# A change to a kernel

A Trainium2 kernel in raw Bass. Each change is traced through the code before it is run; then its result is given, and at the end why.

## The inputs

From the reference program:

~~~python
D_MODEL = 1024
BATCH = 1
SEQ = 512
DEPTH = 1
D_MIX = D_MODEL
D_A = D_MIX // 2
D_B = D_MIX - D_A
HEAD_A = 64
G_A = D_A // HEAD_A
HEAD_B = 64
H_B = D_B // HEAD_B
CHUNK = 128
DECAY_RANK = 64
ICLR_RANK = 64
LN_EPS = 1e-5
GN_EPS = 64e-5
ALPHA = (2 * DEPTH) ** 0.25
BETA = (8 * DEPTH) ** -0.25
N_COLS_A = 3 * D_A
N_COLS_B = 4 * D_B + DECAY_RANK + ICLR_RANK
N_COLS = N_COLS_A + N_COLS_B
DEPTH_2 = 2
CTX_LEN = 256
GRID_W = 64
N_MIXERS = 3
E_BRANCH = 2 * D_MODEL
MLA_HEADS = D_MODEL // 64
MLA_NOPE = 128
MLA_ROPE = 64
MLA_V = 128
MLA_WIDTH = MLA_HEADS * MLA_V
MLA_Q_RANK = D_MODEL // 4
MLA_KV_RANK = D_MODEL // 8
MLA_SPLITS = (MLA_Q_RANK, MLA_Q_RANK + MLA_KV_RANK, MLA_Q_RANK + MLA_KV_RANK + MLA_ROPE)
MLA_IN = MLA_Q_RANK + MLA_KV_RANK + MLA_ROPE + MLA_WIDTH
ROPE_BASE = 10000.0
Q_BLOCK = 128
S5_GROUP = 16
S5_GROUPS = E_BRANCH // S5_GROUP
S5_STATE = 64
S5_CHUNK = 128
DT_MIN = 0.001
DT_MAX = 0.1
CONV_WIDTH = 31
CONV_PAD = CONV_WIDTH // 2
def setup_inputs(seed=0):
    out = dict(first_inputs(seed))
    for name, value in second_inputs(seed + 1).items():
        if name != "x":
            out[name + "_2"] = value
    return out
def setup_inputs(seed=0):
    import zlib
    import numpy as np
    out = dict(_drawn_inputs(seed))
    spreads = {}
    factors = {'b_ada': 3.985,
     'ln_v_g': 8.0,
     'ln_v_b': 8.0,
     'b_spatial': 3.405,
     'w_up': 3.04,
     'k_k': 5.125,
     'k_a': 3.3,
     'gn_g': 7.695,
     'gn_b': 8.0,
     'ln_b': 2.761,
     'c_2': 2.767,
     'ctx_2': 8.0,
     'c_ctx_2': 8.0,
     'b_mod_2': 8.0,
     'mla_w_in_2': 2.946,
     'mla_q_norm_2': 8.0,
     'mla_kv_norm_2': 8.0,
     'mla_w_uq_2': 8.0,
     'mla_w_uk_2': 8.0,
     'mla_w_uv_2': 3.115,
     'mla_w_out_2': 3.155,
     's5_w_in_2': 4.412,
     's5_lam_re_2': 64.0,
     's5_lam_im_2': 64.0,
     's5_log_dt_2': 64.0,
     's5_b_re_2': 64.0,
     's5_b_im_2': 64.0,
     's5_c_re_2': 64.0,
     's5_c_im_2': 64.0,
     's5_d_2': 4.871,
     's5_w_glu_2': 4.421,
     's5_b_glu_2': 51.104,
     's5_w_out_2': 4.358}
    for name, (base, spread) in spreads.items():
        noise = np.random.default_rng([zlib.crc32(name.encode()), seed]).standard_normal(out[name].shape)
        drawn = base * np.exp(spread * noise) if base else spread * noise
        out[name] = __import__('jax').numpy.asarray(drawn.astype(out[name].dtype))
    for name, factor in factors.items():
        out[name] = (out[name] * factor).astype(out[name].dtype)
    return out
~~~

## The kernel

This version passes the check below. Parts that the changes do not touch are left out, as marked.

~~~python
import math
from contextlib import ExitStack
import numpy as np
import concourse.bass as bass
from concourse import mybir
ALU = mybir.AluOpType
ACT = mybir.ActivationFunctionType
AX = mybir.AxisListType
F32 = mybir.dt.float32
F32R = mybir.dt.float32r
P = 128
BANK = 512
D = 1024
KD = D // P
T = 512
# ... lines 16 to 18 left out
TT = T // P
D_A = D_B = D // 2
HEAD = 64
NPAIR = D_B // P
CHUNK = 64
NCHUNK = T // CHUNK
W_IN_TILES = 29
IN_ORDER = [*range(4, 8), *range(0, 4), *range(8, W_IN_TILES)]
LEVELS = 5
# ... lines 28 to 35 left out
GROUPS, STATE, GS = 128, 64, 16
PAIRS = GROUPS // 2
STEP = 8
C_LAT, C_CTX = T // STEP, CTX // STEP
# ... lines 40 to 47 stand in the diff
    ("k_a", NPAIR), ("r_k", NPAIR), ("gn_g", NPAIR), ("gn_b", NPAIR), ("ln_g", KD), ("ln_b", KD),
    ("c_2", KD), ("c_ctx_2", KD), ("b_mod_0", 3 * KD), ("b_mod_1", 3 * KD), ("ln_g_20", KD),
# ... lines 50 to 56 left out
def constants():
    r = np.arange(P)
    row, col = r[:, None], r[None, :]
    same = lambda n: row // n == col // n
    masks = {
        "ident": row == col,
# ... lines 63 to 77 stand in the diff
    ang_r = np.floor(pos / 64)[:, None] * inv
    ang_c = (pos % 64)[:, None] * inv
# ... lines 80 to 87 stand in the diff
    s += [("w_mod_0", i, SLOT, ("mod0", i)) for i in range(3 * KD)]
    s += [("w_mod_1", i, SLOT, ("mod1", i)) for i in range(3 * KD)]
# ... lines 90 to 98 left out
class Count:
    def __init__(self, semaphore, table):
        self.semaphore, self.table, self.value = semaphore, table, 0
    def mark(self, *step):
        self.table[step] = (self.semaphore, self.value)
    def up(self, *step):
        self.value += 1
        if step:
            self.mark(*step)
        return self.value
def build(nc, io, known):
    stream = weight_stream()
    slot_of = {key: n for n, (_, _, _, key) in enumerate(stream)}
    memory = ExitStack()
    with memory:
        psum = memory.enter_context(nc.psum_tensor("psum", [P, 8, BANK], F32))
        pe_done = memory.enter_context(nc.semaphore("pe_done"))
        act_done = memory.enter_context(nc.semaphore("act_done"))
        dve_done = memory.enter_context(nc.semaphore("dve_done"))
# ... lines 118 to 120 left out
        pe_count, act_count = Count("pe", steps), Count("act", steps)
        dve_count, pool_count = Count("dve", steps), Count("pool", steps)
        def at(*step):
            who, count = known.get(step, ("pe", 1))
            return done[who], count
        small_loaded = memory.enter_context(nc.semaphore("small_loaded"))
        x_loaded = memory.enter_context(nc.semaphore("x_loaded"))
        ctx_loaded = memory.enter_context(nc.semaphore("ctx_loaded"))
        gmlp_loaded = memory.enter_context(nc.semaphore("gmlp_loaded"))
        stored = memory.enter_context(nc.semaphore("stored"))
        slot_loaded = [memory.enter_context(nc.semaphore(f"slot_loaded_{i}")) for i in range(RING)]
        s5_loaded = [memory.enter_context(nc.semaphore(f"s5_loaded_{i}")) for i in range(4)]
        lam_loaded = memory.enter_context(nc.semaphore("lam_loaded"))
        table_loaded = memory.enter_context(nc.semaphore("table_loaded"))
        lags_moved = [memory.enter_context(nc.semaphore(f"lags_moved_{i}")) for i in range(4)]
# ... lines 136 to 142 stand in the diff
        misc = sb(memory, "misc", [18 * KD])
        ada = misc[:, 0:3 * KD]
        mods = [misc[:, (3 + 6 * i) * KD:(9 + 6 * i) * KD].rearrange("p (i v) -> p i v", v=2) for i in range(2)]
# ... lines 146 to 155 stand in the diff
        def slot(key):
            return ring[:, slot_of[key] % RING, :]
        def tile_w(key, k, width=P):
            return slot(key)[:, k * width:(k + 1) * width]
        def need_slot(e, key):
            n = slot_of[key]
            e.wait_ge(slot_loaded[n % RING], 16 * (n // RING + 1))
        def bank(n, a=0, b=BANK):
            return psum[:, n, a:b]
        def flat(a, b):
            return psum[:, :, :].rearrange("p b n -> p (b n)")[:, a:b]
        def over(ap, n):
            return ap.unsqueeze(1).broadcast_to([P, n, ap.shape[-1]])
        def along(ap, n):
            return ap.unsqueeze(2).broadcast_to([P, ap.shape[-1], n])
        MOD_BATCH = 2 * 3 * KD // (2 * NPAIR)
# ... lines 172 to 202 stand in the diff
            dve.wait_ge(*at("mod2", n, "turned"))
            nc.vector.tensor_tensor(mods[layer][:, a:b, :], bank(bank_no, 0, 2 * MOD_BATCH).rearrange("p (i v) -> p i v", v=2),
                                    along(col(f"b_mod_{layer}")[:, a:b], 2), ALU.add).then_inc(dve_done, 1)
            dve.wait_ge(dve_done, dve_count.up("mod2", n, "added"))
            if b == 3 * KD:
                nc.vector.tensor_scalar(mods[layer][:, KD:2 * KD, :], mods[layer][:, KD:2 * KD, :], 1.0, None,
                                        ALU.add).then_inc(dve_done, 1)
                dve.wait_ge(dve_done, dve_count.up("mod2", n, "added"))
# ... lines 211 to 220 left out
                            ins = nc.tensor.matmul(o, mask("ones"), src[:, k, a:a + n],
                                                   start=(k == 0), stop=(k == KD - 1))
# ... lines 223 to 334 left out
                    ins = nc.tensor.matmul(bank(7, i, i + 1), ada_row[0:1, i * P:(i + 1) * P], mask("ones")[0:1, 0:1],
                                           start=True, stop=True)
# ... lines 337 to 353 left out
        rkvg = sb(first, "rkvg", [16, T])
# ... lines 355 to 368 left out
        in_w_act, _, in_w_pool, in_w_pe = split_weights("in_w", in_w, [("in", m) for m in IN_ORDER[4:]])
# ... lines 370 to 377 left out
        def project_pe(pe):
            values = split_values(h_split)
# ... lines 380 to 502 left out
        def mixing_dve(dve):
            dve.wait_ge(*at("in", "mm", W_IN_TILES - 1))
            for q in range(4):
                dve.wait_ge(*at("mixing", q))
                m3 = mixT[:, q, :].rearrange("p (t c) -> p t c", t=TT)
                nc.vector.tensor_tensor(m3, bank(6 + q % 2).rearrange("p (t c) -> p t c", t=TT),
                                        over(b_sp[:, q, :], TT), ALU.add).then_inc(dve_done, 1)
# ... lines 510 to 512 left out
                dve.wait_ge(*at("silu_g", q))
                nc.vector.tensor_tensor(mixT[:, q, :], mixT[:, q, :], gT[:, q, :], ALU.mult).then_inc(dve_done, 1)
# ... lines 515 to 521 stand in the diff
        g_cm = sb(rw, "g_cm", [T])
        k_cm = sb(rw, "k_cm", [T])
# ... lines 524 to 528 left out
        b_cm = sb(rw, "b_cm", [T])
        be_cm = sb(rw, "be_cm", [T])
# ... lines 531 to 552 stand in the diff
        def rwkv_start_act(act):
            nc.scalar.activation(wdad[0:64, :], wdad[0:64, :], ACT.Tanh).then_inc(act_done, 1)
            act.wait_ge(act_done, act_count.up("tanh_wd"))
        def rwkv_prep_pe(pe, q):
            if q == 0:
                pe.wait_ge(*at("tanh_wd"))
# ... lines 559 to 588 stand in the diff
                ins.then_inc(pe_done, 1)
                pe_count.up("rw", q, "turned", tt)
        def rwkv_prep_act(act, q):
# ... lines 592 to 594 left out
            nc.scalar.activation(a_cm[:, :], bank(0), ACT.Sigmoid, bias=col("w0", q)).then_inc(act_done, 1)
# ... lines 596 to 616 left out
        def rwkv_prep_dve(dve, q):
            v = nc.vector
            r_, k_, v_ = rkvg[:, q, :], rkvg[:, 4 + q, :], rkvg[:, 8 + q, :]
# ... lines 620 to 656 left out
            v.tensor_tensor(b_cm[:, :], b_rate[:, :], k_cm[:, :], ALU.mult).then_inc(dve_done, 1)
# ... lines 658 to 660 left out
            v.tensor_tensor(k_cm[:, :], k_new[:, :], k_cm[:, :], ALU.mult).then_inc(dve_done, 1)
            dve.wait_ge(dve_done, dve_count.up())
            v.tensor_tensor(ke_cm[:, :], k_new[:, :], ke_cm[:, :], ALU.mult).then_inc(dve_done, 1)
# ... lines 664 to 789 stand in the diff
                nc.scalar.activation(unit["AKV", e][:, :, :], tt4(bank(4 * e, 0, 256)), ACT.Copy).then_inc(act_done, 1)
                act.wait_ge(act_done, act_count.up("rw", q, "AKV_copied", e))
            for e in range(2):
                act.wait_ge(*at("rw", q, "W", e))
# ... lines 794 to 801 stand in the diff
                    pool.wait_ge(*at("rw", q, "AT_copied", e))
                    if level > 2:
                        pool.wait_ge(*at("rw", q, ("U", level - 2), e))
                    elif q > 0:
                        pool.wait_ge(*at("rw", q - 1, "unit_mm"))
                    nc.gpsimd.tensor_tensor(unit["AL", e][:, level % 2, :, :], unit["AT", e][:, :, :],
                                            over(mask(f"level{level}"), TT), ALU.mult).then_inc(pool_done, 1)
                    pool.wait_ge(pool_done, pool_count.up("rw", q, ("AL", level), e))
        def rwkv_unit_dve(dve, q):
            v = nc.vector
# ... lines 812 to 839 stand in the diff
                for e in range(2):
                    b = 4 * e
# ... lines 842 to 877 stand in the diff
                pe_count.up("gn", q, "sum")
                pe.wait_ge(*at("gn", q, "sq"))
                nc.tensor.matmul(bank(2 * (q % 2) + 1), mask("block_ones"), tmp[:, :], start=True, stop=True).then_inc(pe_done, 1)
                pe_count.up("gn", q, "ss")
        def group_norm_act(act):
            for q in range(NPAIR):
                act.wait_ge(*at("gn", q, "ss"))
                nc.scalar.activation(kk[:, :], bank(2 * (q % 2) + 1), ACT.Sqrt, bias=eps[:, 1:2], scale=1.0 / HEAD).then_inc(act_done, 1)
                act.wait_ge(act_done, act_count.up("gn", q, "std"))
            for q in range(NPAIR):
# ... lines 888 to 894 stand in the diff
                dve.wait_ge(*at("gn", q, "sum"))
                v.scalar_tensor_tensor(out=y, in0=bank(2 * (q % 2)), scalar=-1.0 / HEAD, in1=y, op0=ALU.mult, op1=ALU.add).then_inc(dve_done, 1)
# ... lines 897 to 917 left out
        mix_w_act, _, mix_w_pool, mix_w_pe = split_weights("out_w", out_w, [("out", m) for m in range(KD)])
        stat = sb(o1, "stat", [2, T])
        def out_pe(pe):
            values = split_values(mix_split)
# ... lines 922 to 1012 left out
                        ins = nc.tensor.matmul(o, mask("ones"), sq3[:, 0, a:a + n], start=True, stop=True)
# ... lines 1014 to 1020 left out
                            ins = nc.tensor.matmul(o, mask("ones"), (sq3[:, 1, a:a + n], h2q[:, a:a + n])[i],
                                                   start=(i == 0), stop=(i == 1))
# ... lines 1023 to 1027 left out
                    nc.tensor.matmul(bank(6), mask("dup"), q_pos[:, 0, :], start=True, stop=True).then_inc(pe_done, 1)
# ... lines 1029 to 1135 left out
        def mla_in_act(act):
            for m in range(20):
                act.wait_ge(*at("mla_in", "mm", m))
                src = both(2 * (m % 3))
# ... lines 1140 to 1202 left out
        def head_pe(pe, h):
            mm = nc.tensor.matmul
            def scores(u):
# ... lines 1206 to 1212 left out
                cs, rp = queries(h, u)
# ... lines 1214 to 1230 left out
            def values(hh):
                pe.wait_ge(*at("pt", UNITS * hh + 5))
                if hh + 1 < HEADS:
                    pe.wait_ge(*at("q_raw", hh + 1))
                for o, pt, kt in ((both(0)[:, 0:CTX], pt_ctx, 2), (bank(1), pt_lat, 6)):
                    for k in range(kt):
                        ins = mm(o, ckv_tm[:, k, :], pt[:, k, :], start=(k == 0), stop=(k == kt - 1))
                ins.then_inc(pe_done, 1)
                pe_count.up("values", hh)
# ... lines 1240 to 1439 left out
        TILE_PAIRS = PAIRS // KE
        TPD = 2 * TILE_PAIRS
        bc = sb(s5, "bc", [4, TPD, GS])
        b_bar = sb(s5, "b_bar", [2, 2, TPD, GS])
# ... lines 1444 to 1447 left out
        table = sb(s5, "table", [2, 2, TPD, C_ALL])
# ... lines 1449 to 1451 left out
        lag_m = sb(s5, "lag_m", [2, 2 * TILE_PAIRS, P])
        y_tm = sb(s5, "y_tm", [STEP, P])
# ... lines 1454 to 1460 stand in the diff
        def s5_start_dve(dve):
            v = nc.vector
            for k in range(KD):
                v.tensor_scalar(h3[:, k, :, 0:C_CTX], ctxT[:, k, :].rearrange("p (c s) -> p s c", s=STEP),
                                mods[1][:, KD + k, 0:1], mods[1][:, k, 0:1], ALU.mult, ALU.add).then_inc(dve_done, 1)
# ... lines 1466 to 1470 left out
            v.tensor_tensor(eye[0:2 * GS, :], mask("ident")[0:2 * GS, 0:GS], mask("ident")[0:2 * GS, GS:2 * GS],
                            ALU.add).then_inc(dve_done, 1)
# ... lines 1473 to 1490 left out
        def b_pow_pool(pool, m):
# ... lines 1492 to 1497 left out
            part = pool_tmp[:, :].rearrange("p (t s i) -> p t s i", t=TILE_PAIRS, s=STEP)
# ... lines 1499 to 1509 left out
        def c_pow_dve(dve, m, i):
# ... lines 1511 to 1518 left out
            part = dve_tmp[:, :].rearrange("p (t s i) -> p t s i", t=TPD, s=n)
# ... lines 1520 to 1576 left out
        def u_act(act, m, hf):
# ... lines 1578 to 1582 left out
            src = psum[0:C_ALL, hf, :].rearrange("p (s g i) -> p g s i", s=4, i=GS)
# ... lines 1584 to 1613 left out
        def lags_dve(dve, m):
            if m >= KE:
                return
            rows = slice(0, 2 * GS)
            for hf in range(2):
# ... lines 1619 to 1621 left out
                src = psum[rows, 4, :].rearrange("p (g n) -> p g n", g=2)[:, :, 0:240]
# ... lines 1623 to 1633 left out
        def turn_pe(pe, n):
# ... lines 1635 to 1652 left out
            for e in range(2):
                src = u_tm[0:C_ALL, m % 2, 2 * pair + e, :, :].rearrange("p s i -> p (s i)")
                ins = nc.tensor.transpose(bank(3, e * C_ALL, (e + 1) * C_ALL), src, mask("ident")[0:C_ALL, 0:C_ALL])
            ins.then_inc(pe_done, 1)
            pe_count.up("s5", "u_turned", n)
        def turn_act(act, n):
# ... lines 1659 to 1668 left out
            src = bank(3, 0, 2 * C_ALL).rearrange("p (e c) -> p e c", e=2)
# ... lines 1670 to 1749 left out
                ins = nc.tensor.transpose(bank(2, s * C_LAT, (s + 1) * C_LAT), y_tm[0:C_LAT, s, :], mask("ident")[0:C_LAT, 0:C_LAT])
# ... lines 1751 to 1851 left out
        w_act, w_dve, _, w_pe = split_weights("glu_w", w_split, glu_keys)
        out_w_act, out_w_dve, _, out_w_pe = split_weights("s5_out_w", w_split, [("s5_out", i) for i in range(2 * KD)])
# ... lines 1854 to 1938 left out
        def output_sync(sp):
            for k in range(KD):
                sp.wait_ge(*at("ln3", "out", k))
                sp.dma_start(io["out"][:, k, :], z3[:, k, :]).then_inc(stored, 16)
            sp.wait_ge(stored, 16 * KD)
# ... lines 1944 to 1950 stand in the diff
                if n == 8:
                    sp.dma_start(lnv[:, :, :], io["lnv"].partition_broadcast(P)).then_inc(gmlp_loaded, 16)
                    sp.dma_start(w_sp[:, :, :], io["w_sp"]).then_inc(gmlp_loaded, 16)
                    for e2 in range(2):
                        sp.dma_start(b_sp[64 * e2:64 * e2 + 64, :, :], io["b_sp"][e2].partition_broadcast(64)).then_inc(gmlp_loaded, 16)
# ... lines 1956 to 1992 left out
        def _(pe):
# ... lines 1994 to 2019 left out
        def _(act):
# ... lines 2021 to 2047 left out
        def _(dve):
# ... lines 2049 to 2080 left out
        def _(pool):
# ... lines 2082 to 2105 left out
    return np.concatenate([w, b, a, d, c], axis=-1)
# ... lines 2107 to 2152 left out
OUT_SHAPE = (P, KD, T)
def program(nc, shapes, known):
    io = {name: nc.dram_tensor(f"in_{name}", shape, F32, kind="ExternalInput").ap() for name, shape in shapes.items()}
    io["lags"] = nc.dram_tensor("lags", (2, GS, 8, 240), F32, kind="Internal").ap()
    io["out"] = nc.dram_tensor("outT", OUT_SHAPE, F32, kind="ExternalOutput").ap()
# ... lines 2158 to 2169 left out
~~~

## The check

Each version is built for the chip and then run in the instruction-level simulator with its race detector on. The run must end, and the outputs must be finite and agree with the reference within bounds. A version can fail by a data race, a semaphore race, a deadlock, NaN or inf, wrong values, a read of memory that it has not written, or a refusal by the build. The simulator fills memory that was never written with NaN and refuses most reads of bytes that still belong to an earlier tile.

## Change 1, to the kernel above

~~~diff
--- before.py
+++ after.py
@@ -40,8 +40,9 @@
 C_ALL = C_CTX + C_LAT
 SLOT = KD * P
 RING = 6
-MASKS = ["ident", "ones", "block_ones", "dup", "diag2_lower", "diag2_upper", "incl_upper",
-         "strict_upper", "level1", "level2", "level3", "level4", "level5"]
+MASKS = ["ident", "ones", "block_ones", "dup"]
+CHUNK_MASKS = ["diag2_lower", "diag2_upper", "incl_upper", "strict_upper",
+               "level1", "level2", "level3", "level4", "level5"]
 TABLES = {"reset": T, "rope": T}
 COLUMNS = [
     ("c", KD), ("b_ada", 3 * KD), ("mu_b", 17), ("w0", NPAIR), ("a0", NPAIR), ("k_k", NPAIR),
@@ -63,15 +64,17 @@
         "ones": np.ones((P, P)),
         "block_ones": same(64),
         "dup": row % 64 == col % 64,
-        "diag2_lower": same(2) & (col < row),
-        "diag2_upper": same(2) & (row < col),
-        "incl_upper": same(CHUNK) & (row <= col),
-        "strict_upper": same(CHUNK) & (row < col),
     }
+    t, u = row % CHUNK, np.arange(CHUNK)[None, :]
+    near = lambda n: t // n == u // n
+    masks["diag2_lower"] = near(2) & (u < t)
+    masks["diag2_upper"] = near(2) & (t < u)
+    masks["incl_upper"] = t <= u
+    masks["strict_upper"] = t < u
     for level in range(1, LEVELS + 1):
         n = 2 ** level
-        masks[f"level{level}"] = same(2 * n) & (row // n < col // n)
-    out = {k: np.asarray(masks[k], np.float32) for k in MASKS}
+        masks[f"level{level}"] = near(2 * n) & (t // n < u // n)
+    out = {k: np.asarray(masks[k], np.float32) for k in MASKS + CHUNK_MASKS}
     out["reset"] = np.tile((np.arange(T) % CHUNK != 0).astype(np.float32), (P, 1))
     pos = np.arange(T, dtype=np.float32)
     inv = (np.float32(10000.0) ** (-np.arange(16, dtype=np.float32) / np.float32(16))).astype(np.float32)
@@ -80,8 +83,11 @@
     ang = np.concatenate([ang_r, ang_r, ang_c, ang_c], axis=-1).astype(np.float32)
     sign = np.repeat(np.array([-1, 1, -1, 1], np.float32), 16)
     out["rope"] = np.concatenate([np.cos(ang).T, (np.sin(ang) * sign).T]).astype(np.float32)
-    return np.ascontiguousarray(np.concatenate([out[k] for k in MASKS + list(TABLES)], axis=1))
-N_CONST = len(MASKS) * P + sum(TABLES.values())
+    return np.ascontiguousarray(np.concatenate([out[k] for k in MASKS + CHUNK_MASKS + list(TABLES)], axis=1))
+N_MASKS = len(MASKS) * P + len(CHUNK_MASKS) * CHUNK
+N_CONST = N_MASKS + sum(TABLES.values())
+N_LAGS, N_B_BAR = 2 * 8 * 240 // 2, 2 * 8 * GS
+CONST_ROOM = max(N_CONST, len(MASKS) * P + N_LAGS + N_B_BAR)
 def weight_stream():
     s = [("w_ada", i, SLOT, ("ada", i)) for i in range(3 * KD)]
     s += [("w_in", i, SLOT, ("in", i)) for i in IN_ORDER]
@@ -136,7 +142,7 @@
         def sb(stack, name, shape):
             return stack.enter_context(nc.sbuf_tensor(name, [P] + shape, F32))
         ring = sb(memory, "ring", [RING, SLOT])
-        const = sb(memory, "const", [N_CONST])
+        const = sb(memory, "const", [CONST_ROOM])
         cols = sb(memory, "cols", [N_COLUMNS])
         xT = sb(memory, "xT", [KD, T])
         eps = sb(memory, "eps", [4])
@@ -146,10 +152,13 @@
         vec2 = misc[:, 15 * KD:17 * KD].rearrange("p (i v) -> p i v", v=2)
         silu_c = misc[:, 17 * KD:18 * KD].unsqueeze(2)
         def mask(name):
+            if name in CHUNK_MASKS:
+                n = len(MASKS) * P + CHUNK_MASKS.index(name) * CHUNK
+                return const[:, n:n + CHUNK]
             n = MASKS.index(name)
             return const[:, n * P:(n + 1) * P]
-        reset = const[:, len(MASKS) * P:len(MASKS) * P + T]
-        rope = const[:, len(MASKS) * P + T:len(MASKS) * P + 2 * T]
+        reset = const[:, N_MASKS:N_MASKS + T]
+        rope = const[:, N_MASKS + T:N_MASKS + 2 * T]
         def col(name, i=None):
             a, n = COLUMN_AT[name]
             return cols[:, a:a + n] if i is None else cols[:, a + i:a + i + 1]
@@ -172,31 +181,17 @@
         def mod_batch(n):
             layer, first_tile = divmod(n * MOD_BATCH, 3 * KD)
             return layer, range(first_tile, first_tile + MOD_BATCH)
-        def mod2_place(n, j):
-            return psum[0:2, 7 - n % 2 - j // 4, (j % 4) * P:(j % 4 + 1) * P]
-        def mod2_pe(pe, n, a, b):
+        def mod2_pe(pe, n, bank_no, a, b):
             layer, batch = mod_batch(n)
             for j in range(a, b):
                 key = (f"mod{layer}", batch[j])
                 need_slot(pe, key)
                 for k in range(KD):
-                    ins = nc.tensor.matmul(mod2_place(n, j), vec2[:, k, :], tile_w(key, k), start=(k == 0), stop=(k == KD - 1))
+                    ins = nc.tensor.matmul(bank(bank_no, 2 * j, 2 * j + 2), tile_w(key, k), vec2[:, k, :],
+                                           start=(k == 0), stop=(k == KD - 1))
                 ins.then_inc(pe_done, 1)
                 pe_count.up("free", slot_of[key])
-                pe_count.mark("mod2", n, "row", j)
-        def mod2_rows_dve(dve, n):
-            for a, b in ((0, 4), (4, MOD_BATCH)):
-                dve.wait_ge(*at("mod2", n, "row", MOD_BATCH - 1))
-                nc.vector.tensor_copy(mod_row[0:2, n % 2, a * P:b * P],
-                                      psum[0:2, 7 - n % 2 - a // 4, 0:(b - a) * P]).then_inc(dve_done, 1)
-                dve.wait_ge(dve_done, dve_count.up("mod2", n, "rows"))
-        def mod2_turn_pe(pe, n, b):
-            pe.wait_ge(*at("mod2", n, "rows"))
-            for j in range(MOD_BATCH):
-                ins = nc.tensor.matmul(bank(b, 2 * j, 2 * j + 2), mod_row[0:2, n % 2, j * P:(j + 1) * P],
-                                       mask("ident")[0:2, 0:2], start=True, stop=True)
-            ins.then_inc(pe_done, 1)
-            pe_count.up("mod2", n, "turned")
+                pe_count.mark("mod2", n, "turned")
         def mod2_dve(dve, n, bank_no):
             layer, batch = mod_batch(n)
             a, b = batch[0], batch[-1] + 1
@@ -515,7 +510,6 @@
                 dve.wait_ge(dve_done, dve_count.up("mixT", q))
         gm.close()
         rw = ExitStack()
-        mod_row = sb(rw, "mod_row", [2, MOD_BATCH * P])
         up = sb(rw, "up", [D_B])
         kscale = sb(rw, "kscale", [2, NPAIR])
         a_cm = sb(rw, "a_cm", [T])
@@ -531,22 +525,26 @@
         tm = sb(rw, "tm", [TT, 4, P])
         unit = {}
         for e in range(2):
-            for name in ("Z", "ZT", "AT", "U", "RBT", "RKT", "AKT", "W"):
-                unit[name, e] = sb(rw, f"{name}_{e}", [TT, P])
-            unit["AL", e] = sb(rw, f"AL_{e}", [2, TT, P])
+            for name in ("Z", "ZT", "AT", "U", "RBT", "RKT", "AKT"):
+                unit[name, e] = sb(rw, f"{name}_{e}", [TT, CHUNK])
+            unit["W", e] = sb(rw, f"W_{e}", [TT, P])
+            unit["AL", e] = sb(rw, f"AL_{e}", [2, TT, CHUNK])
             unit["AKV", e] = sb(rw, f"AKV_{e}", [TT, HEAD])
         r_read = sb(rw, "r_read", [T])
-        carry = sb(rw, "carry", [NCHUNK, P])
+        decay_eye = sb(rw, "decay_eye", [NCHUNK, HEAD])
+        carry = sb(rw, "carry", [NCHUNK, HEAD])
         inject = sb(rw, "inject", [NCHUNK, HEAD])
-        states = sb(rw, "states", [NCHUNK, P])
+        states = sb(rw, "states", [NCHUNK, HEAD])
         def half(e):
             return slice(64 * e, 64 * e + 64)
         def tt4(ap):
             return ap.rearrange("p (t c) -> p t c", t=TT)
+        def blocks(b):
+            return tt4(bank(b, 0, TT * CHUNK))
+        def by_parity(ap, odd):
+            return ap.rearrange("p (t o c) -> p t o c", o=2, c=CHUNK)[:, :, odd, :]
         def rwkv_start_dve(dve):
             nc.vector.tensor_scalar(kscale[:, 0, :], col("k_a"), -1.0, 1.0, ALU.mult, ALU.add).then_inc(dve_done, 1)
-            dve.wait_ge(dve_done, dve_count.up())
-            nc.vector.memset(carry[:, :, :], 0.0).then_inc(dve_done, 1)
             dve.wait_ge(dve_done, dve_count.up())
             nc.vector.memset(states[:, :, :], 0.0).then_inc(dve_done, 1)
             dve.wait_ge(dve_done, dve_count.up("states_zero"))
@@ -559,30 +557,26 @@
                 pe.wait_ge(gmlp_loaded, 16 * 6)
             cs = slice(q * P, (q + 1) * P)
             if q > 0:
-                pe.wait_ge(*at("mod2", 2 * q - 2, "added"))
+                pe.wait_ge(*at("mod2", 2 * q - 1, "added"))
                 pe.wait_ge(*at("rw", q - 1, "y_copied"))
                 pe.wait_ge(*at("rw", q - 1, "state_added", NCHUNK - 1))
             nc.tensor.matmul(bank(0), up[0:64, cs], wdad[0:64, :], start=True, stop=True).then_inc(pe_done, 1)
             pe_count.up("rw", q, "w_raw")
             nc.tensor.matmul(bank(1), up[64:128, cs], wdad[64:128, :], start=True, stop=True).then_inc(pe_done, 1)
             pe_count.up("rw", q, "a_raw")
-            if q > 0:
-                mod2_turn_pe(pe, 2 * q - 1, 4)
-            mod2_pe(pe, 2 * q, 0, 1)
+            mod2_pe(pe, 2 * q, 7, 0, 1)
             pe.wait_ge(*at("rw", q, "k_sq"))
             nc.tensor.matmul(bank(2), mask("block_ones"), tmp[:, :], start=True, stop=True).then_inc(pe_done, 1)
             pe_count.up("rw", q, "k_ss")
-            mod2_pe(pe, 2 * q, 1, MOD_BATCH - 1)
+            mod2_pe(pe, 2 * q, 7, 1, MOD_BATCH - 1)
             pe.wait_ge(*at("rw", q, "rk"))
             nc.tensor.matmul(bank(3), mask("block_ones"), tmp[:, :], start=True, stop=True).then_inc(pe_done, 1)
             pe_count.up("rw", q, "rk_sum")
-            mod2_pe(pe, 2 * q, MOD_BATCH - 1, MOD_BATCH)
+            mod2_pe(pe, 2 * q, 7, MOD_BATCH - 1, MOD_BATCH)
             pe.wait_ge(*at("rw", q, "operands"))
             for tt in range(TT):
-                if tt == 0 and q > 0:
-                    pe.wait_ge(*at("mod2", 2 * q - 1, "added"))
-                if tt == 2:
-                    pe.wait_ge(*at("mod2", 2 * q, "rows"))
+                if tt == TT - 1:
+                    pe.wait_ge(*at("mod2", 2 * q, "added"))
                 ts = slice(tt * P, (tt + 1) * P)
                 for n, src in enumerate((a_cm[:, ts], be_cm[:, ts], ke_cm[:, ts], rkvg[:, 8 + q, ts])):
                     ins = nc.tensor.transpose(bank(4 + tt, n * P, (n + 1) * P), src, mask("ident"))
@@ -664,126 +658,142 @@
             dve.wait_ge(dve_done, dve_count.up())
             v.tensor_tensor(r_, r_, g_cm[:, :], ALU.mult).then_inc(dve_done, 1)
             dve.wait_ge(dve_done, dve_count.up("rw", q, "operands"))
-            if q > 0:
-                mod2_dve(dve, 2 * q - 1, 4)
+            mod2_dve(dve, 2 * q, 7)
             dve.wait_ge(*at("rw", q, "rk_sum"))
             v.tensor_tensor(k_, bank(3), v_, ALU.mult).then_inc(dve_done, 1)
             dve.wait_ge(dve_done, dve_count.up("rw", q, "bonus"))
-            mod2_rows_dve(dve, 2 * q)
         def rwkv_unit_pe(pe, q):
             r_ = rkvg[:, q, :]
             mm = nc.tensor.matmul
-            def products(e, b, lhs, rhs, name, *waits):
+            def products(b, lhs, rhs, name, *waits):
+                for w in waits:
+                    pe.wait_ge(*at(*w))
+                for c in range(NCHUNK):
+                    tt, odd = divmod(c, 2)
+                    cs = slice(c * CHUNK, (c + 1) * CHUNK)
+                    for e in range(2):
+                        ins = mm(psum[half(odd), 4 * e + b, tt * CHUNK:(tt + 1) * CHUNK], lhs[half(e), cs], rhs[half(e), cs],
+                                 start=True, stop=True)
+                ins.then_inc(pe_done, 1)
+                pe_count.up("rw", q, name)
+            def turns(e, b, lhs, rhs, name, *waits):
                 for w in waits:
                     pe.wait_ge(*at(*w))
                 for tt in range(TT):
-                    ts = slice(tt * P, (tt + 1) * P)
-                    ins = mm(bank(b, tt * P, (tt + 1) * P), lhs[half(e), ts], rhs[half(e), ts], start=True, stop=True)
-                ins.then_inc(pe_done, 1)
-                pe_count.up("rw", q, name, e)
-            def turns(e, b, lhs, rhs, name, *waits, out=None, width=P):
-                for w in waits:
-                    pe.wait_ge(*at(*w))
-                for tt in range(TT):
-                    o = bank(b, tt * width, (tt + 1) * width) if out is None else out(tt)
-                    ins = mm(o, lhs(tt), rhs(tt), start=True, stop=True)
+                    for odd in range(2):
+                        ins = mm(psum[half(odd), b, tt * CHUNK:(tt + 1) * CHUNK], lhs(half(odd), tt), rhs(half(odd), tt),
+                                 start=True, stop=True)
                 ins.then_inc(pe_done, 1)
                 pe_count.up("rw", q, name, e)
             pe.wait_ge(*at("rw", q, "bonus"))
             pe.wait_ge(*at("rw", q, "tm", TT - 1))
-            for e in range(2):
-                b = 4 * e
-                products(e, b + 0, a_cm, b_cm, "A")
-                products(e, b + 1, b_cm, a_cm, "AT")
-                products(e, b + 2, b_cm, r_, "RBT")
-                products(e, b + 3, k_cm, r_, "RKT")
-            for e in range(2):
-                products(e, 4 * e, k_cm, a_cm, "AKT", ("rw", q, "Z0", e))
+            products(0, a_cm, b_cm, "A")
+            products(1, b_cm, a_cm, "AT")
+            products(2, b_cm, r_, "RBT")
+            products(3, k_cm, r_, "RKT")
+            products(0, k_cm, a_cm, "AKT", ("rw", q, "Z0", 0), ("rw", q, "Z0", 1))
             for level in range(1, LEVELS + 1):
                 last = level == LEVELS
                 for e in range(2):
                     b = 4 * e
-                    Z, ZT, U = unit["Z", e], unit["ZT", e], unit["U", e]
-                    AL = unit["AL", e]
+                    Z, AL = unit["Z", e], unit["AL", e]
                     pe.wait_ge(*at("rw", q, "AT_copied", e))
-                    turns(e, b + 1, lambda tt: AL[:, level % 2, tt, :], lambda tt: Z[:, tt, :], ("U", level),
+                    turns(e, b + 1, lambda h, tt: AL[h, level % 2, tt, :], lambda h, tt: Z[h, tt, :], ("U", level),
                           ("rw", q, ("AL", level), e), ("rw", q, ("Z", level - 1), e))
                 for e in range(2):
                     b = 4 * e
-                    Z, ZT, U = unit["Z", e], unit["ZT", e], unit["U", e]
+                    ZT, U = unit["ZT", e], unit["U", e]
                     waits = [("rw", q, ("U_copied", level), e), ("rw", q, ("ZT", level - 1), e)]
                     if level == 1:
                         waits += [("rw", q, "RBT_masked", e), ("rw", q, "RKT_masked", e)]
                     if not last:
-                        turns(e, b + 2, lambda tt: ZT[:, tt, :], lambda tt: U[:, tt, :], ("dZ", level), *waits)
-                    turns(e, b + 3, lambda tt: U[:, tt, :], lambda tt: ZT[:, tt, :], ("dZT", level), *waits)
-            vt = lambda tt, e: tm[:, tt, 3, half(e)]
+                        turns(e, b + 2, lambda h, tt: ZT[h, tt, :], lambda h, tt: U[h, tt, :], ("dZ", level), *waits)
+                    turns(e, b + 3, lambda h, tt: U[h, tt, :], lambda h, tt: ZT[h, tt, :], ("dZT", level), *waits)
             for e in range(2):
-                turns(e, 4 * e, lambda tt: unit["AKT", e][:, tt, :], lambda tt: vt(tt, e), "AKV",
-                      ("rw", q, "AKT_masked", e), width=HEAD)
+                AKT = unit["AKT", e]
+                turns(e, 4 * e, lambda h, tt: AKT[h, tt, :], lambda h, tt: tm[h, tt, 3, half(e)], "AKV",
+                      ("rw", q, "AKT_masked", e))
             for e in range(2):
                 b = 4 * e + 1
-                ZT = unit["ZT", e]
+                ZT, AKV = unit["ZT", e], unit["AKV", e]
                 pe.wait_ge(*at("rw", q, "AKV_copied", e))
                 pe.wait_ge(*at("rw", q, ("ZT", LEVELS), e))
                 for tt in range(TT):
-                    mm(bank(b, tt * P, tt * P + HEAD), ZT[:, tt, :], tm[:, tt, 0, half(e)], start=True, stop=True)
-                    ins = mm(bank(b, tt * P + HEAD, (tt + 1) * P), ZT[:, tt, :], unit["AKV", e][:, tt, :],
-                             start=True, stop=True)
+                    for part in range(2):
+                        for odd in range(2):
+                            h = half(odd)
+                            src = tm[h, tt, 0, half(e)] if part == 0 else AKV[h, tt, :]
+                            ins = mm(psum[h, b, tt * P + part * HEAD:tt * P + (part + 1) * HEAD], ZT[h, tt, :], src,
+                                     start=True, stop=True)
                 ins.then_inc(pe_done, 1)
                 pe_count.up("rw", q, "W", e)
             for e in range(2):
                 W, RBT, RKT = unit["W", e], unit["RBT", e], unit["RKT", e]
-                turns(e, 2, lambda tt: W[:, tt, 0:HEAD], lambda tt: RBT[:, tt, :], "r_read",
-                      ("rw", q, "W_copied", e), ("rw", q, ("Z", LEVELS - 1), 0), ("rw", q, ("Z", LEVELS - 1), 1),
-                      out=lambda tt: psum[half(e), 2, tt * P:(tt + 1) * P])
+                if e == 0:
+                    pe.wait_ge(*at("rw", q, ("Z", LEVELS - 1), 0))
+                    pe.wait_ge(*at("rw", q, ("Z", LEVELS - 1), 1))
+                pe.wait_ge(*at("rw", q, "W_copied", e))
                 for tt in range(TT):
-                    o = psum[half(e), 3, tt * P:(tt + 1) * P]
-                    mm(o, W[:, tt, HEAD:P], RBT[:, tt, :], start=(tt == 0), stop=False, skip_group_check=True)
-                    mm(o, vt(tt, e), RKT[:, tt, :], start=False, stop=False, skip_group_check=True)
-                for odd in range(2):
-                    rows = half(odd)
-                    for tt in range(TT):
+                    for odd in range(2):
+                        h = half(odd)
+                        ins = mm(psum[half(e), 2 + 4 * odd, tt * CHUNK:(tt + 1) * CHUNK], W[h, tt, 0:HEAD], RBT[h, tt, :],
+                                 start=True, stop=True)
+                ins.then_inc(pe_done, 1)
+                pe_count.up("rw", q, "r_read", e)
+                for tt in range(TT):
+                    for part in range(2):
+                        for odd in range(2):
+                            h = half(odd)
+                            lhs, rhs = ((W[h, tt, HEAD:P], RBT[h, tt, :]), (tm[h, tt, 3, half(e)], RKT[h, tt, :]))[part]
+                            mm(psum[half(e), 3 + 4 * odd, tt * CHUNK:(tt + 1) * CHUNK], lhs, rhs,
+                               start=(tt == 0 and part == 0), stop=False, skip_group_check=True)
+                for tt in range(TT):
+                    for odd in range(2):
+                        rows = half(odd)
                         o = psum[half(e), 4 * odd, tt * HEAD:(tt + 1) * HEAD]
                         mm(o, W[rows, tt, 0:HEAD], tm[rows, tt, 1, half(e)], start=True, stop=True)
-                        o = psum[half(e), 4 * odd, 256 + tt * HEAD:256 + (tt + 1) * HEAD]
-                        mm(o, tm[rows, tt, 1, half(e)], W[rows, tt, HEAD:P], start=True, stop=False)
-                        ins = mm(o, tm[rows, tt, 2, half(e)], tm[rows, tt, 3, half(e)], start=False, stop=True)
+                    for part in range(2):
+                        for odd in range(2):
+                            rows = half(odd)
+                            o = psum[half(e), 4 * odd, 256 + tt * HEAD:256 + (tt + 1) * HEAD]
+                            lhs, rhs = ((tm[rows, tt, 1, half(e)], W[rows, tt, HEAD:P]),
+                                        (tm[rows, tt, 2, half(e)], tm[rows, tt, 3, half(e)]))[part]
+                            ins = mm(o, lhs, rhs, start=(part == 0), stop=(part == 1))
                 ins.then_inc(pe_done, 1)
                 pe_count.up("rw", q, "chunks", e)
             pe_count.mark("rw", q, "unit_mm")
             for c in range(NCHUNK):
+                tt, odd = divmod(c, 2)
+                cs = slice(c * CHUNK, (c + 1) * CHUNK)
                 if c > 0:
                     pe.wait_ge(*at("rw", q, "state_added", c))
                 else:
                     pe.wait_ge(*at("states_zero"))
                     pe.wait_ge(*at("rw", q, "r_read_copied"))
-                ins = mm(bank(3, c * CHUNK, (c + 1) * CHUNK), states[:, c, :], r_read[:, c * CHUNK:(c + 1) * CHUNK],
-                         start=False, stop=(c == NCHUNK - 1), skip_group_check=True)
+                for e in range(2):
+                    ins = mm(psum[half(e), 3 + 4 * odd, tt * CHUNK:(tt + 1) * CHUNK], states[half(e), c, :], r_read[half(e), cs],
+                             start=False, stop=(tt == TT - 1), skip_group_check=True)
                 if c == NCHUNK - 1:
                     ins.then_inc(pe_done, 1)
                     pe_count.up("rw", q, "y")
                 if c < NCHUNK - 1:
-                    pe.wait_ge(*at("rw", q, "carry", c))
-                    o = bank(7, c * HEAD, (c + 1) * HEAD)
+                    pe.wait_ge(*at("rw", q, "carry"))
                     for e in range(2):
-                        ins = mm(o, carry[:, c, :], states[:, c, e * HEAD:(e + 1) * HEAD],
-                                 start=(e == 0), stop=(e == 1))
+                        ins = mm(psum[half(e), 5, c * HEAD:(c + 1) * HEAD], carry[half(e), c, :], states[half(e), c, :],
+                                 start=True, stop=True)
                     ins.then_inc(pe_done, 1)
                     pe_count.up("rw", q, "state_mm", c)
                 if c < MOD_BATCH:
-                    mod2_pe(pe, 2 * q + 1, c, c + 1)
-                if c == NCHUNK - 2:
-                    mod2_turn_pe(pe, 2 * q, 1)
+                    mod2_pe(pe, 2 * q + 1, 1, c, c + 1)
         def rwkv_unit_act(act, q):
             for e in range(2):
-                act.wait_ge(*at("rw", q, "AT", e))
-                nc.scalar.activation(unit["AT", e][:, :, :], tt4(bank(4 * e + 1)), ACT.Copy).then_inc(act_done, 1)
+                act.wait_ge(*at("rw", q, "AT"))
+                nc.scalar.activation(unit["AT", e][:, :, :], blocks(4 * e + 1), ACT.Copy).then_inc(act_done, 1)
                 act.wait_ge(act_done, act_count.up("rw", q, "AT_copied", e))
             for level in range(1, LEVELS + 1):
                 for e in range(2):
                     act.wait_ge(*at("rw", q, ("U", level), e))
-                    nc.scalar.activation(unit["U", e][:, :, :], tt4(bank(4 * e + 1)), ACT.Copy).then_inc(act_done, 1)
+                    nc.scalar.activation(unit["U", e][:, :, :], blocks(4 * e + 1), ACT.Copy).then_inc(act_done, 1)
                     act.wait_ge(act_done, act_count.up("rw", q, ("U_copied", level), e))
             for e in range(2):
                 act.wait_ge(*at("rw", q, "AKV", e))
@@ -794,8 +804,9 @@
                 nc.scalar.activation(unit["W", e][:, :, :], tt4(bank(4 * e + 1)), ACT.Copy).then_inc(act_done, 1)
                 act.wait_ge(act_done, act_count.up("rw", q, "W_copied", e))
             act.wait_ge(*at("rw", q, "y"))
-            nc.scalar.activation(rkvg[:, q, :], bank(3), ACT.Copy).then_inc(act_done, 1)
-            act.wait_ge(act_done, act_count.up("rw", q, "y_copied"))
+            for odd in range(2):
+                nc.scalar.activation(by_parity(rkvg[:, q, :], odd), blocks(3 + 4 * odd), ACT.Copy).then_inc(act_done, 1)
+                act.wait_ge(act_done, act_count.up("rw", q, "y_copied"))
         def rwkv_unit_pool(pool, q):
             for level in range(1, LEVELS + 1):
                 for e in range(2):
@@ -812,28 +823,28 @@
             for e in range(2):
                 b = 4 * e
                 Z, ZT = unit["Z", e], unit["ZT", e]
-                dve.wait_ge(*at("rw", q, "A", e))
-                v.tensor_tensor(Z[:, :, :], tt4(bank(b)), over(mask("diag2_lower"), TT), ALU.mult).then_inc(dve_done, 1)
-                dve.wait_ge(dve_done, dve_count.up())
-                v.tensor_tensor(Z[:, :, :], Z[:, :, :], over(mask("ident"), TT), ALU.add).then_inc(dve_done, 1)
+                dve.wait_ge(*at("rw", q, "A"))
+                v.tensor_tensor(Z[:, :, :], blocks(b), over(mask("diag2_lower"), TT), ALU.mult).then_inc(dve_done, 1)
+                dve.wait_ge(dve_done, dve_count.up())
+                v.tensor_tensor(Z[:, :, :], Z[:, :, :], over(mask("dup")[:, 0:CHUNK], TT), ALU.add).then_inc(dve_done, 1)
                 dve.wait_ge(dve_done, dve_count.up("rw", q, "Z0", e))
                 dve_count.mark("rw", q, ("Z", 0), e)
                 dve.wait_ge(*at("rw", q, "AT_copied", e))
                 v.tensor_tensor(ZT[:, :, :], unit["AT", e][:, :, :], over(mask("diag2_upper"), TT), ALU.mult).then_inc(dve_done, 1)
                 dve.wait_ge(dve_done, dve_count.up())
-                v.tensor_tensor(ZT[:, :, :], ZT[:, :, :], over(mask("ident"), TT), ALU.add).then_inc(dve_done, 1)
+                v.tensor_tensor(ZT[:, :, :], ZT[:, :, :], over(mask("dup")[:, 0:CHUNK], TT), ALU.add).then_inc(dve_done, 1)
                 dve.wait_ge(dve_done, dve_count.up("rw", q, ("ZT", 0), e))
             for e in range(2):
                 b = 4 * e
-                dve.wait_ge(*at("rw", q, "RKT", e))
-                v.tensor_tensor(unit["RBT", e][:, :, :], tt4(bank(b + 2)), over(mask("incl_upper"), TT),
+                dve.wait_ge(*at("rw", q, "RKT"))
+                v.tensor_tensor(unit["RBT", e][:, :, :], blocks(b + 2), over(mask("incl_upper"), TT),
                                 ALU.mult).then_inc(dve_done, 1)
                 dve.wait_ge(dve_done, dve_count.up("rw", q, "RBT_masked", e))
-                v.tensor_tensor(unit["RKT", e][:, :, :], tt4(bank(b + 3)), over(mask("incl_upper"), TT),
+                v.tensor_tensor(unit["RKT", e][:, :, :], blocks(b + 3), over(mask("incl_upper"), TT),
                                 ALU.mult).then_inc(dve_done, 1)
                 dve.wait_ge(dve_done, dve_count.up("rw", q, "RKT_masked", e))
-                dve.wait_ge(*at("rw", q, "AKT", e))
-                v.tensor_tensor(unit["AKT", e][:, :, :], tt4(bank(b)), over(mask("strict_upper"), TT),
+                dve.wait_ge(*at("rw", q, "AKT"))
+                v.tensor_tensor(unit["AKT", e][:, :, :], blocks(b), over(mask("strict_upper"), TT),
                                 ALU.mult).then_inc(dve_done, 1)
                 dve.wait_ge(dve_done, dve_count.up("rw", q, "AKT_masked", e))
             for level in range(1, LEVELS + 1):
@@ -842,36 +853,34 @@
                     Z, ZT = unit["Z", e], unit["ZT", e]
                     dve.wait_ge(*at("rw", q, ("dZT", level), e))
                     if level < LEVELS:
-                        v.tensor_tensor(Z[:, :, :], tt4(bank(b + 2)), Z[:, :, :], ALU.add).then_inc(dve_done, 1)
+                        v.tensor_tensor(Z[:, :, :], blocks(b + 2), Z[:, :, :], ALU.add).then_inc(dve_done, 1)
                         dve.wait_ge(dve_done, dve_count.up("rw", q, ("Z", level), e))
-                    v.tensor_tensor(ZT[:, :, :], tt4(bank(b + 3)), ZT[:, :, :], ALU.add).then_inc(dve_done, 1)
+                    v.tensor_tensor(ZT[:, :, :], blocks(b + 3), ZT[:, :, :], ALU.add).then_inc(dve_done, 1)
                     dve.wait_ge(dve_done, dve_count.up("rw", q, ("ZT", level), e))
             dve.wait_ge(*at("rw", q, "r_read", 1))
-            v.tensor_tensor(r_read[:, :], bank(2), rkvg[:, q, :], ALU.add).then_inc(dve_done, 1)
-            dve.wait_ge(dve_done, dve_count.up("rw", q, "r_read_copied"))
+            for odd in range(2):
+                v.tensor_tensor(by_parity(r_read[:, :], odd), blocks(2 + 4 * odd), by_parity(rkvg[:, q, :], odd),
+                                ALU.add).then_inc(dve_done, 1)
+                dve.wait_ge(dve_done, dve_count.up("rw", q, "r_read_copied"))
+            ends = g_cm[:, :].rearrange("p (c t) -> p c t", t=CHUNK)[:, :, CHUNK - 1:CHUNK]
+            v.tensor_tensor(decay_eye[:, :, :], over(mask("dup")[:, 0:HEAD], NCHUNK), ends.broadcast_to([P, NCHUNK, HEAD]),
+                            ALU.mult).then_inc(dve_done, 1)
+            dve.wait_ge(dve_done, dve_count.up())
             dve.wait_ge(*at("rw", q, "chunks", 1))
-            ends = g_cm[:, :].rearrange("p (c t) -> p c t", t=CHUNK)
-            for c in range(NCHUNK):
-                src = bank(4 * (c % 2), (c // 2) * HEAD, (c // 2 + 1) * HEAD)
-                for e in range(2):
-                    v.scalar_tensor_tensor(out=carry[half(e), c, half(e)], in0=mask("ident")[half(e), half(e)],
-                                           scalar=ends[half(e), c, CHUNK - 1:CHUNK], in1=src[half(e), :],
-                                           op0=ALU.mult, op1=ALU.add).then_inc(dve_done, 1)
-                    dve.wait_ge(dve_done, dve_count.up("rw", q, "carry", c))
-                if c == 0:
-                    for odd in range(2):
-                        v.tensor_copy(inject[:, odd:NCHUNK:2, :], tt4(bank(4 * odd, 256, 512))).then_inc(dve_done, 1)
-                        dve.wait_ge(dve_done, dve_count.up())
+            for odd in range(2):
+                v.tensor_tensor(carry[:, odd:NCHUNK:2, :], blocks(4 * odd), decay_eye[:, odd:NCHUNK:2, :],
+                                ALU.add).then_inc(dve_done, 1)
+                dve.wait_ge(dve_done, dve_count.up("rw", q, "carry"))
+            for odd in range(2):
+                v.tensor_copy(inject[:, odd:NCHUNK:2, :], tt4(bank(4 * odd, 256, 512))).then_inc(dve_done, 1)
+                dve.wait_ge(dve_done, dve_count.up())
             for c in range(NCHUNK - 1):
                 dve.wait_ge(*at("rw", q, "state_mm", c))
-                for e in range(2):
-                    v.tensor_tensor(states[half(e), c + 1, half(e)], bank(7, c * HEAD, (c + 1) * HEAD)[half(e), :],
-                                    inject[half(e), c, :], ALU.add).then_inc(dve_done, 1)
-                    dve.wait_ge(dve_done, dve_count.up("rw", q, "state_added", c + 1))
-            mod2_rows_dve(dve, 2 * q + 1)
-            mod2_dve(dve, 2 * q, 1)
+                v.tensor_tensor(states[:, c + 1, :], bank(5, c * HEAD, (c + 1) * HEAD), inject[:, c, :],
+                                ALU.add).then_inc(dve_done, 1)
+                dve.wait_ge(dve_done, dve_count.up("rw", q, "state_added", c + 1))
+            mod2_dve(dve, 2 * q + 1, 1)
         def group_norm_pe(pe):
-            mod2_turn_pe(pe, 2 * NPAIR - 1, 4)
             for q in range(NPAIR):
                 pe.wait_ge(*at("rw", q, "y_copied"))
                 nc.tensor.matmul(bank(2 * (q % 2)), mask("block_ones"), rkvg[:, q, :], start=True, stop=True).then_inc(pe_done, 1)
@@ -888,7 +897,6 @@
                 nc.scalar.activation(rkvg[:, 12 + q, :], rkvg[:, 12 + q, :], ACT.Silu).then_inc(act_done, 1)
                 act.wait_ge(act_done, act_count.up("gn", q, "gate"))
         def group_norm_dve(dve):
-            mod2_dve(dve, 2 * NPAIR - 1, 4)
             v = nc.vector
             for q in range(NPAIR):
                 y = rkvg[:, q, :]
@@ -1454,7 +1462,7 @@
         skip = sb(s5, "skip", [PAIRS])
         eye = sb(s5, "eye", [GS])
         u_tm = ctxT[:, :, :].rearrange("p k t -> p (k t)").rearrange("p (b g s i) -> p b g s i", b=2, s=STEP, i=GS)
-        b_bar = const[:, N_CONST - 2 * TPD * GS:N_CONST].rearrange("p (r t i) -> p r t i", r=2, i=GS)
+        b_bar = const[:, CONST_ROOM - 2 * TPD * GS:CONST_ROOM].rearrange("p (r t i) -> p r t i", r=2, i=GS)
         lags = const[:, 4 * P:4 * P + 2 * 4 * 240].rearrange("p (b g n) -> p b g n", b=2, n=240)
         mod_c, mod_s, zs = (dve_tmp[:, i * 4 * C_ALL:(i + 1) * 4 * C_ALL].rearrange("p (d r c) -> p d r c", d=2, r=2)
                             for i in range(3))
@@ -1944,7 +1952,7 @@
         block = memory.enter_context(nc.Block())
         @block.sync
         def _(sp):
-            sp.dma_start(const[:, :], io["const"]).then_inc(small_loaded, 16)
+            sp.dma_start(const[:, 0:N_CONST], io["const"]).then_inc(small_loaded, 16)
             sp.dma_start(cols[:, :], io["cols"]).then_inc(small_loaded, 16)
             sp.dma_start(xT[:, :, :], io["xT"]).then_inc(x_loaded, 16)
             for n, (tensor, i, floats, _) in enumerate(stream):
~~~

### Trace

1. The hunks, in order.
 - Constants: four 128-wide masks remain and nine become 64 wide; `N_MASKS` and `CONST_ROOM` are new.
 - `const` is sized by `CONST_ROOM`, and `mask`, `reset` and `rope` get new offsets.
 - `mod2_pe` now writes columns 2j..2j+2 of one bank directly. The rows copy, the turn and `mod_row` go.
 - `unit` tiles other than `W` and `AKV`, `carry` and `states` shrink to 64 wide, and `decay_eye`, `blocks` and `by_parity` are new. The memset of `carry` goes.
 - Prep: mod2 batch 2q uses bank 7, with waits moved.
 - Unit PE: 64x64 products on half rows and half partitions. y lies in banks 3 and 7, r_read in 2 and 6, state_mm in 5, mod2 batch 2q+1 in 1.
 - ACT, DVE: copies by parity, a `carry` in two instructions, and one state add per chunk.
 - `group_norm`: mod2 calls go.
 - S5: `b_bar` is taken from the end of `CONST_ROOM`; the const DMA is cut to `0:N_CONST`.

2. Constant layout. N_MASKS = 4\*128 + 9\*64 = 1088 and N_CONST = 1088 + 1024 = 2112. N_LAGS = 1920 and N_B_BAR = 256, so CONST_ROOM = max(2112, 2688) = 2688, exactly the old 13\*128 + 1024. `lags` covers 512..2432. `b_bar` covers 2432..2688 if TPD is 8, which N_B_BAR assumes and 16 tiles of 4 pairs (E_BRANCH/128 = 16) give. They are disjoint.
 Does anything read 2112..2688 unloaded? Only `b_bar` names those bytes, and its address there is the old one. `rope` moves from 2176 to 1600..2112. Lags overlapped part of it before (2176..2432) and overlap all of it now; its last readers (MLA) and the first lag writes stand in left-out lines. The stage order puts rope use before S5, and lag buffer 1 already overwrote rope.

3. Mask values. A has rows t on partitions half(odd) and columns u within the chunk. `near(2) & (u < t)` with `t = row % 64` matches the diagonal block of the old mask. The shapes broadcast (128,1) with (1,64) to (128,64). The added identity is `mask("dup")[:, 0:CHUNK]`, true where p % 64 == j, which is the identity for both halves.

4. mod2. MOD_BATCH = 48/8 = 6. Each j runs eight matmuls from `start=(k == 0)` into two columns, out[128,2]. The next j's start clears bits over the whole bank, yet j-1 is already complete and its data stay. `turned` is marked at each j, so the table keeps j = 5. The DVE reads columns 0..12, which are all written.
 Bank 7: PE finishes batch 2q before it waits for `operands`, and the DVE calls `mod2_dve(dve, 2 * q, 7)` after producing `operands`; no cycle. PE waits for `added` at `tt == TT - 1` before the transpose into bank 7. At q > 0, `y_copied` of q-1 precedes the bank-7 write, and `y_copied` is raised twice with the last count kept, so the bank-7 read is covered. At q = 0 the old code already wrote bank 7 at the same point.
 Bank 1: batch 2q+1 starts after PE has waited for `W_copied` 0 and 1. The next `a_raw` into bank 1 waits for `("mod2", 2 * q - 1, "added")`. Both are closed.

5. Removed from `group_norm_pe`: the wait on `rows` of batch 7. Can `ss` of q = 0 overwrite bank 1 while the DVE still reads batch 7? That matmul waits for `("gn", 0, "sq")`. The printed DVE code subtracts the mean in place in y after `sum`, and std uses ss/HEAD with no mean term, so sq must follow the centring, which on the DVE follows `mod2_dve(dve, 2 * q + 1, 1)`. The producer of sq itself is left out. Bank 0 for `sum`: the DVE's `carry` and `inject` reads precede the state adds, and PE waited for `state_added` 7.

6. Products. For c = 0, 1, 7: rows half(e), output half(odd), bank 4e+b, columns tt\*64. Do two row tiles meet in one bank? Bank 4e+b depends on e, so each bank sees one row tile. In `turns` rows half(odd) write half(odd), so two row tiles share a bank in different quadrants. The Trainium skill's PSUM page reports the collision by bank and 32-partition quadrant, and different quadrants ran clean for pairs of two engines, though it also quotes the vendor's stricter wording by bank for row tiles.

7. Reuse. AKT into banks 0 and 4 waits for Z0 of both heads, and Z0 read them. U waits for AT_copied. First dZ waits for RBT_masked and RKT_masked. Later levels wait for Z and ZT of the level before. AKV waits for AKT_masked. W waits for ZT at level 5, which follows U_copied 5. r_read in banks 2 and 6 waits for Z(4) of both heads, the last reader of dZ. Bank 3 and 7 readers, ZT(5) for both heads, were waited for at W.

8. y accumulation. For e = 0: row tile odd writes half(0) of bank 3+4\*odd. `start` holds at tt = 0, part 0, once for each odd, in different banks. Columns of tt = 1..3 find clear bits, overwrite, and then part 1 adds. e = 1 starts on other quadrants. Until the state matmuls no other start touches banks 3 and 7: chunks use 0 and 4, mod2 uses 1, state_mm uses 5. The state matmul at c adds into column tt of bank 3+4\*odd, matching the ACT's `by_parity`.
 At c = 0, rows half(1) write bank 3 half(1), earlier written by row tile 0. Could they run together? The chunk matmuls of e = 1 lie between, 24 of them, and the skill has matmuls start and complete in program order.

9. Chunks. Bank 4\*odd, half(e). In the part loop bank 0 starts, bank 4 starts, bank 0 adds, bank 4 adds. No start in the same bank lies between a pair, so the sum survives. Columns 0..256 and 256..512 are separate.

10. Carry and states. `decay_eye[p, c, j]` = dup times g_cm at the chunk end, shape [128,8,64]. Plus `blocks(4 * odd)` [128,4,64] into `odd:NCHUNK:2`, it equals the old block of `carry`. One PSUM input each. The removed memset is not missed: all of `carry` is written before `pe.wait_ge(*at("rw", q, "carry"))` passes, which waits for the second count. `states[:, 0, :]` remains zero from the memset, and c+1 = 1..7 is written before use. state_mm into bank 5 follows W_copied 1; each later one waits for `state_added`, so the DVE read and PE write of bank 5 alternate.

11. Renamed marks: `A`, `AT`, `RKT`, `AKT` are waited for without e, and `products` marks them without e. All four products are issued before PE waits for Z0, so AT_copied and Z0 advance. `AL` on Pool is [TT,64] with the [128,64] mask; U(level-2) still carries e. SBUF use in `rw` falls.

12. Weighing. No fault was found in the printed lines. The riskiest new access is the `ss` matmul of group norm into bank 1 after batch 7, closed by the wait on sq, which depends on the DVE past `mod2_dve`. Next are the shared banks of `turns`, closed by different quadrants. The forecast is a pass.

Verdict before the run: it passes the check (chance of passing: 85 in 100).

### Result

The version failed with a data race.

~~~text
PsumBankConflict: PSUM bank conflict (core 0): PE WRITE(psum) and the earlier PE WRITE(psum) both use PSUM bank 3, partitions 64-95, and nothing orders them: the earlier instruction is PE instruction #1467 and engine PE is only synchronized with PE instructions through #1452. PSUM collision: two Tensor Engine matmuls from different row tiles (stationary operands at SBUF partitions 0 and 64, tiling mode 64x64) write the same PSUM bank quadrant (partitions 64-127 and 64-127) without ordering. The PE array runs different row tiles of one tiling mode concurrently; on trn2 this is NRT error 1004 (PSUM_COLLISION) at 4 or more fp32 columns per matmul and silently wrong sums at 1-2 columns.
Prior Instruction I-2698 :  PE Matmult out=[dt.float32@psum_set+263872:[[4096, 64], [1, 64]]] in=[dt.float32@RKT_1_set+192:[[256, 64], [1, 64]], dt.float32@tm_set+1984:[[2048, 64], [1, 64]]] start_tensor_calc=False stop_tensor_calc=False tile_size=(64, 64) tile_position=(0, 64) 
Current Instruction I-2727 :  PE Matmult out=[dt.float32@psum_set+263680:[[4096, 64], [1, 64]]] in=[dt.float32@r_read_set+32768:[[512, 64], [1, 64]], dt.float32@states_set+32768:[[512, 64], [1, 64]]] start_tensor_calc=False stop_tensor_calc=False tile_size=(64, 64) tile_position=(64, 64) 
~~~

## Trying a fix

The earlier write (#1467) reads `RKT_1` at column 192 on row tile 0: e = 1, tt = 3, part 1, odd = 0, into `half(1)` of bank 3. The current write is the state matmul at c = 0, e = 1, on row tile 64 into the same quadrants. After the sixteen r_read matmuls of e = 1, ending at #1452, come sixteen y matmuls; #1467 is the fifteenth. At c = 0 the newest PE event PE has waited for is `r_read` 1, through `r_read_copied`. The change's `states[half(e), c, :]` operand brings the second row tile, and step 8 took the 24 intervening matmuls as ordering. PE must wait for completion of `chunks` 1 before c = 0. Bank 7 at c = 1 is already covered: `state_added` follows `carry`, which follows `chunks` 1.

~~~diff
--- before.py
+++ after.py
@@ -771,4 +771,5 @@
                     pe.wait_ge(*at("states_zero"))
                     pe.wait_ge(*at("rw", q, "r_read_copied"))
+                    pe.wait_ge(*at("rw", q, "chunks", 1))
                 for e in range(2):
                     ins = mm(psum[half(e), 3 + 4 * odd, tt * CHUNK:(tt + 1) * CHUNK], states[half(e), c, :], r_read[half(e), cs],
~~~

`chunks` 1 is raised by a PE matmul issued after #1467, so the wait orders both quadrants of bank 3 before any state matmul. It names an increment already issued, so it cannot deadlock, and later increments of `pe_done` come after it. The row tile changes in banks 0, 2, 4 and 6 are covered by the AKV copies and the `Z` waits. What remains is a second fault in the group norm or in S5, partly behind left-out lines; a pass is expected. Chance of passing: 86 in 100.

The patched version passed the check.

The run confirms that a wait for `chunks` 1 before c = 0 removes the report, and the check then reports no other fault; the patched version was not run on a chip. It cures the fault. It gives up any overlap of the c = 0 matmuls with the `chunks` matmuls of e = 1, a little more order than an increment on the last y matmul would need. No other place to mend shows. Two points of the try need correcting. The r_read matmuls of e = 1 are eight, four values of `tt` by two of `odd`, not sixteen; the sixteen y matmuls and the place of #1467 among them are right. In banks 0, 2, 4 and 6 the row tile also changes between the products and `turns`, and there the waits for `AKT_masked` and `RBT_masked` cover it.

## Why change 1 failed

The deciding rule is in the message and in the Trainium skill's page on PSUM: different row tiles of one tiling mode that write one bank and quadrant need synchronization by software. Before the change the y and state matmuls took all 128 rows of `W`, `tm` and `states`, so no two row tiles met in bank 3. The page makes a collision an error on trn2, but whether 26 matmuls in between leave any overlap was not run, so chip harm is unclear.

The trace in hindsight. Step 8 met the exact pair and closed it wrongly: "The chunk matmuls of e = 1 lie between, 24 of them, and the skill has matmuls start and complete in program order." The count is right, and one y matmul and the e = 0 state matmul also lie between. The closure is not. Program order of starts and completions does not say that two row tiles never write together. The same skill has row tiles running concurrently and leaves it to software to keep them off one bank. That pulls against its in-order passage, and the checker asks for a semaphore.

The printed waits showed the gap: only `states_zero` and `r_read_copied` stand before c = 0, and `carry` stands after its y matmuls.

Step 6 compared row tiles within a product, and step 7 tested reuse against readers; neither compared successive PE writers.

Step 2 holds a false statement that did no harm: "Only `b_bar` names those bytes". By its own figures `lags` covers 512..2432, so `lags` names 2112..2432 as well, and those bytes are no longer loaded. The lag writes stand in left-out lines, and the patched version passed with this layout.

To carry over. When full-height matmuls are split into half-row tiles, list for each PSUM bank and quadrant the successive PE writers with their stationary start partitions. Where the row tile changes within one tiling mode, look for a wait on a semaphore or an explicit drain that covers the earlier writer, and do not accept issue order.
